# A change to a kernel

A Trainium2 kernel in Tile. Each change is traced through the code before it is run; then its result is given, and at the end why.

## The inputs

From the reference program:

~~~python
D_MODEL = 2048
BATCH = 1
SEQ = 256
DEPTH = 1
N_MIXERS = 3
N_HEADS = 16
HEAD_DIM = D_MODEL // N_HEADS
D_FF = 4 * D_MODEL
CONV_WIDTH = 31
MOBA_BLOCK = 256
MOBA_TOPK = 3
MOBA_Q_CHUNK = 16
FOX_Q_BLOCK = 128
NORM_EPS = 1e-6
NEG_INF = -1e30
LAYER_MIXERS = tuple(i % N_MIXERS for i in range(DEPTH))
N_CONV = LAYER_MIXERS.count(0)
N_MOBA = LAYER_MIXERS.count(1)
N_FOX = LAYER_MIXERS.count(2)
HEAD_DIM_2 = 128
N_HEADS_A = D_MODEL // 256
N_KV_A = max(1, N_HEADS_A // 4)
N_HEADS_B = D_MODEL // 256
GRID_W = 64
NA_ROWS = 8
NA_COLS = 16
Q_BLOCK = 128
ROPE_THETA = 10000.0
ROPE_AXIS_DIM = HEAD_DIM_2 // 2
D_FF_2 = -(-(8 * D_MODEL) // (3 * 256)) * 256
IN_SPLITS = (
    N_HEADS_A * HEAD_DIM_2,
    N_KV_A * HEAD_DIM_2,
    N_KV_A * HEAD_DIM_2,
    N_HEADS_B * HEAD_DIM_2,
    N_HEADS_B * HEAD_DIM_2,
    N_HEADS_B * HEAD_DIM_2,
    D_MODEL,
    D_MODEL,
)
D_IN = sum(IN_SPLITS)
_drawn_inputs = setup_inputs
def setup_inputs(seed=0):
    out = dict(first_inputs(seed))
    for name, value in second_inputs(seed + 1).items():
        if name != "x":
            out[name + "_2"] = value
    return out
def setup_inputs(seed=0):
    import zlib
    import numpy as np
    out = dict(_drawn_inputs(seed))
    spreads = {}
    factors = {'norm1_g': 4.596,
     'norm2_g': 3.33,
     'conv_b_in': 4.764,
     'conv_ln_g': 4.229,
     'conv_ln_b': 4.739,
     'conv_b_out': 2.927,
     'b_ada_2': 5.749,
     'norm1_w_2': 8.0,
     'q_norm_w_2': 8.0,
     'k_norm_w_2': 8.0,
     'nat_rpb_2': 51.242,
     'norm2_w_2': 6.909,
     'conv_dw_b': 3.667}
    for name, (base, spread) in spreads.items():
        noise = np.random.default_rng([zlib.crc32(name.encode()), seed]).standard_normal(out[name].shape)
        drawn = base * np.exp(spread * noise) if base else spread * noise
        out[name] = jnp.asarray(drawn.astype(out[name].dtype))
    for name, factor in factors.items():
        out[name] = (out[name] * factor).astype(out[name].dtype)
    return out
~~~

## The kernel

This version passes the check below.

~~~python
import math
from contextlib import ExitStack
import numpy as np
import concourse.bass as bass
import concourse.tile as tile
from concourse import mybir
F32 = mybir.dt.float32
F32R = mybir.dt.float32r
AF = mybir.ActivationFunctionType
ALU = mybir.AluOpType
AX = mybir.AxisListType
P = 128
D = 2048
KB = D // P
S = 256
HD = 128
GRID_W = 64
NA_ROWS = 8
NA_COLS = 16
CONV_W = 31
D_FF = 8192
D_FF2 = 5632
EPS = 1e-6
SCALE = HD ** -0.5
FF_GROUPS = (16, 14, 14)
AHEAD = 1
CONV_PACE = 1.1
QKV_ORDER = [8, 9, 10, 11, *range(8)] + [b + i for i in range(8) for b in (12, 20, 28)]
_VEC = [
    ("c", 16), ("c_2", 16), ("norm1_g", 16), ("norm2_g", 16), ("mod_b", 96),
    ("conv_b_in", 32), ("conv_dw_b", 16), ("conv_ln_g", 16), ("conv_ln_b", 16),
    ("conv_b_out", 16), ("norm1_w_2", 16), ("norm2_w_2", 16), ("b_ada_2", 96),
    ("final_w_2", 16), ("q_norm_w_2", 1), ("k_norm_w_2", 1), ("conv_dw_w", 16 * CONV_W),
]
VOFF = {}
_o = 0
for _n, _w in _VEC:
    VOFF[_n] = _o
    _o += _w
NVEC = _o
C_COS, C_SIN, C_ROT, C_FLIP, C_ID, C_MASK, NCONST = 0, 256, 512, 640, 768, 896, 960
class Builder:
    def __init__(self, ctx, tc, a):
        self.tc, self.nc, self.a = tc, tc.nc, a
        pool = lambda n, b, **k: ctx.enter_context(tc.tile_pool(name=n, bufs=b, **k))
        self.big = pool("big", 1)
        self.wp = pool("wp", 4)
        self.sp = pool("sp", 4)
        self.tp = pool("tp", 8)
        self.ps = pool("ps", 5, space=bass.MemoryType.PSUM)
        self.n = 0
        self.jobs = []
        self.rate = self.due = 0.0
        self.stages = []
        self.plan, self.ahead = self.weights(), []
    def nm(self, s):
        self.n += 1
        return f"{s}_{self.n}"
    def t1(self, w=S):
        return self.tp.tile([P, w], F32, tag="t1", name=self.nm("t1"))
    def t2(self):
        return self.tp.tile([P, 2, S], F32, tag="t2", bufs=2, name=self.nm("t2"))
    def small(self, w=16):
        return self.tp.tile([P, w], F32, tag="sm", bufs=4, name=self.nm("sm"))
    def keep(self, shape, name):
        return self.big.tile(shape, F32, tag=name, name=name)
    def mmps(self):
        return self.ps.tile([P, 2 * S], F32, tag="mm", name=self.nm("mm"))
    def aux(self):
        return self.ps.tile([P, 2 * S], F32, tag="aux", bufs=3, name=self.nm("aux"))
    def vec(self, name, i=0, n=1):
        o = VOFF[name] + i
        return self.vecs[:, o:o + n]
    def split(self, hi, lo, src):
        self.nc.scalar.copy(hi, src)
        self.nc.vector.tensor_tensor(out=lo, in0=src, in1=hi, op=ALU.subtract)
    def weights(self):
        a = self.a
        out = []
        for j in range(16):
            out += [(a["conv_in"][16 + j], 16, False), (a["conv_in"][j], 16)]
        out += [(a["conv_out"][j], 16) for j in range(16)]
        for g in range(4):
            out += [(a["w1"][g * 16 + j], 16) for j in range(16)]
            out += [(a["w2"][j][:, g * D:(g + 1) * D], 16) for j in range(16)]
        out += [(a["win"][b], 16) for b in QKV_ORDER]
        out += [(a["win"][b], 16) for b in (36, 52)]
        for j in range(16):
            if j < 15:
                out += [(a["win"][b + j + 1], 16) for b in (36, 52)]
            out.append((a["oab"][j], 16))
        out += [(a["wout"][j], 16) for j in range(16)]
        f0 = 0
        for n in FF_GROUPS:
            out += [((a["wg"] if j % 2 == 0 else a["wu"])[f0 + j // 2], 16) for j in range(2 * n)]
            out += [(a["wd"][j][:, f0 * P:(f0 + n) * P], n) for j in range(16)]
            f0 += n
        return out
    def take(self):
        while self.plan and len(self.ahead) <= AHEAD:
            self.ahead.append(self.load_w(*self.plan.pop(0)))
        return self.ahead.pop(0)
    def load_w(self, src, nk=16, parted=True):
        w = self.wp.tile([P, nk, P], F32, tag="wf", name=self.nm("wf"))
        self.nc.sync.dma_start(out=w, in_=src.rearrange("p (k c) -> p k c", c=P))
        if not parted:
            return w
        parts = []
        for k0 in range(0, nk, 8):
            n = min(8, nk - k0)
            wh = self.sp.tile([P, n, P], F32R, tag="wh", name=self.nm("wh"))
            wl = self.sp.tile([P, n, P], F32R, tag="wl", name=self.nm("wl"))
            self.split(wh, wl, w[:, k0:k0 + n, :])
            parts.append((wh, wl))
        return parts
    def mm(self, ps, w, k, x, first, last):
        wh, wl = w[k // 8]
        h, l = wh[:, k % 8, :], wl[:, k % 8, :]
        full = x.rearrange("p a t -> p (a t)")
        def main():
            self.nc.tensor.matmul(ps, lhsT=h, rhs=full, start=first, stop=last, skip_group_check=True)
        def corr():
            self.nc.tensor.matmul(ps[:, :S], lhsT=l, rhs=x[:, 0, :], start=False, stop=False, skip_group_check=True)
        if last:
            corr()
            main()
        else:
            main()
            corr()
    def mm_group(self, ws, x, ks, xs=None):
        xs = xs or ks
        pss = [self.mmps() for _ in ws]
        for i, (k, kx) in enumerate(zip(ks, xs)):
            for ps, w in zip(pss, ws):
                self.mm(ps, w, k, x[:, kx], i == 0, i == len(ks) - 1)
        return pss
    def linear(self, n, x, nk, evict, step=None, lead=3):
        j = 0
        while j < n:
            g = lead if j == 0 else 1
            g = min(g, n - j)
            ws = [self.take() for i in range(g)]
            pss = self.mm_group(ws, x, list(range(nk)))
            for i in range(g):
                evict(j + i, pss[i])
                if step:
                    step()
            j += g
    def total(self, ps, bias=None, out=None):
        nc = self.nc
        tb = self.t1()
        s = self.t1() if out is None else out
        if bias is None:
            nc.scalar.copy(tb, ps[:, S:])
        else:
            nc.scalar.activation(tb, ps[:, S:], AF.Identity, bias=bias)
        nc.vector.tensor_tensor(out=s, in0=ps[:, :S], in1=tb, op=ALU.add)
        return s
    def mod_part(self, src, part, cvec, bias, out):
        nc = self.nc
        H = D // 2
        red = self.small()
        for half in range(2):
            acc = self.wp.tile([P, H], F32, tag="acc", bufs=1, name=self.nm("acc"))
            c0 = part * D + half * H
            for k in range(0, KB, 2):
                w = self.wp.tile([P, 2, H], F32, tag="wf", name=self.nm("wm"))
                nc.sync.dma_start(out=w, in_=src[k * P:(k + 2) * P, c0:c0 + H].rearrange("(k p) c -> p k c", p=P))
                for i in range(2):
                    if k + i == 0:
                        nc.vector.tensor_scalar_mul(acc, w[:, 0], cvec[:, 0:1])
                    else:
                        nc.vector.scalar_tensor_tensor(out=acc, in0=w[:, i], scalar=cvec[:, k + i:k + i + 1], in1=acc,
                                                       op0=ALU.mult, op1=ALU.add)
                yield
            for g in range(2):
                tr = self.aux()
                for j in range(4):
                    nc.tensor.transpose(tr[:, j * P:(j + 1) * P], acc[:, (4 * g + j) * P:(4 * g + j + 1) * P],
                                        self.ident)
                nc.vector.tensor_reduce(out=red[:, 8 * half + 4 * g:8 * half + 4 * g + 4],
                                        in_=tr.rearrange("p (j k) -> p j k", k=P), op=ALU.add, axis=AX.X)
        nc.vector.tensor_add(out=out, in0=red, in1=bias)
        yield
    def mod_part_pe(self, src, part, cpad, bias, out):
        nc = self.nc
        row = self.aux()
        for k in range(KB):
            w = self.wp.tile([P, D], F32, tag="wf", name=self.nm("wm"))
            nc.sync.dma_start(out=w, in_=src[k * P:(k + 1) * P, part * D:(part + 1) * D])
            for j in range(4):
                nc.tensor.matmul(row[32 * j:32 * j + 32, :], lhsT=cpad[:, k], rhs=w[:, j * 512:(j + 1) * 512],
                                 start=(k == 0), stop=(k == KB - 1), skip_group_check=True)
            yield
        rows = self.t2().rearrange("p a t -> p (a t)")
        nc.scalar.copy(rows, row)
        tr = self.aux()
        for b in range(4):
            nc.tensor.transpose(tr[:, b * P:(b + 1) * P], rows[:, b * P:(b + 1) * P], self.ident)
        nc.vector.tensor_tensor(out=out.rearrange("p (j b) -> p j b", j=4),
                                in0=tr.rearrange("p (b j c) -> p j b c", b=4, j=4)[:, :, :, 0],
                                in1=bias.rearrange("p (j b) -> p j b", j=4), op=ALU.add)
        yield
    def run(self, gen):
        for _ in gen:
            pass
    def pace(self, rate):
        self.rate = rate
    def step(self, n=None):
        self.due += self.rate if n is None else n
        while self.due >= 1 and self.jobs:
            self.due -= 1
            while self.jobs:
                try:
                    next(self.jobs[0])
                    break
                except StopIteration:
                    self.jobs.pop(0)
        if not self.jobs:
            self.due = 0.0
    def flush(self):
        while self.jobs:
            self.step(1)
    def advance(self):
        for g in list(self.stages):
            try:
                next(g)
            except StopIteration:
                self.stages.remove(g)
    def rstd(self, ps, out=None):
        nc = self.nc
        v, y, t = self.t1(), self.t1(), self.t1()
        nc.scalar.activation(y, ps, AF.Sqrt, bias=self.eps)
        nc.vector.tensor_scalar_add(v, ps, EPS)
        nc.vector.reciprocal(y, y)
        nc.vector.tensor_tensor(out=t, in0=y, in1=y, op=ALU.mult)
        nc.vector.scalar_tensor_tensor(out=t, in0=t, scalar=-0.5, in1=v, op0=ALU.mult, op1=ALU.mult)
        r = self.t1() if out is None else out
        nc.vector.scalar_tensor_tensor(out=r, in0=t, scalar=1.5, in1=y, op0=ALU.add, op1=ALU.mult)
        return r
    def warm_sqrt(self, src):
        d = self.small(1)
        self.nc.scalar.activation(d, src, AF.Sqrt, scale=0.0, bias=self.eps)
    def sq_into(self, ps, src, first, last, ones=None):
        sq = self.t1()
        self.nc.scalar.activation(sq, src, AF.Square)
        self.nc.tensor.matmul(ps, lhsT=self.ones_d if ones is None else ones, rhs=sq, start=first, stop=last)
    def norm_to(self, dst, ps, a, b):
        nc = self.nc
        r = self.rstd(ps)
        for kb in range(KB):
            h = self.t1()
            nc.vector.tensor_tensor(out=h, in0=self.x[:, kb], in1=r, op=ALU.mult)
            h2 = self.t1()
            nc.scalar.activation(h2, h, AF.Identity, scale=a[:, kb:kb + 1], bias=b[:, kb:kb + 1])
            self.split(dst[:, kb, 0], dst[:, kb, 1], h2)
    def gain(self, name, sc, g):
        t = self.keep([P, 16], name)
        self.nc.vector.scalar_tensor_tensor(out=t, in0=sc, scalar=1.0, in1=g, op0=ALU.add, op1=ALU.mult)
        return t
    def actHL(self, tag):
        return self.big.tile([P, KB, 2, S], F32R, tag=tag, name=self.nm(tag))
    def head_norm_rope(self, q, w):
        nc = self.nc
        ps = self.aux()
        self.sq_into(ps[:, :S], q, True, True, ones=self.ones_h)
        r = self.rstd(ps[:, :S])
        nc.vector.scalar_tensor_tensor(out=q, in0=q, scalar=w, in1=r, op0=ALU.mult, op1=ALU.mult)
        yield
        yield
        rot = self.aux()
        nc.tensor.matmul(rot[:, :S], lhsT=self.rot, rhs=q, start=True, stop=True)
        ta, tb = self.t1(), self.t1()
        nc.vector.tensor_tensor(out=ta, in0=q, in1=self.cos, op=ALU.mult)
        nc.vector.tensor_tensor(out=tb, in0=rot[:, :S], in1=self.sin, op=ALU.mult)
        nc.vector.tensor_tensor(out=q, in0=ta, in1=tb, op=ALU.add)
    def tokens_first(self, v, out):
        nc = self.nc
        tr = self.aux()
        for kb in range(2):
            nc.tensor.transpose(tr[:, kb * P:(kb + 1) * P], v[:, kb * P:(kb + 1) * P], self.ident)
        nc.scalar.copy(out, tr[:, :S])
    def attend(self, q, k, v, dst, bias=None):
        nc = self.nc
        sc = self.aux()
        for b in range(2):
            nc.tensor.matmul(sc[:, b * S:(b + 1) * S], lhsT=q[:, b * P:(b + 1) * P], rhs=k,
                             start=(b == 0), stop=(b == 1), skip_group_check=True)
        p = self.t2()
        m, l = self.small(2), self.small(2)
        if bias is None:
            src = sc.rearrange("p (b k) -> p b k", b=2)
            scale = SCALE
        else:
            src = p
            scale = 1.0
            for b in range(2):
                nc.vector.scalar_tensor_tensor(out=p[:, b], in0=sc[:, b * S:(b + 1) * S], scalar=SCALE, in1=bias[b],
                                               op0=ALU.mult, op1=ALU.add)
        nc.vector.tensor_reduce(out=m, in_=src, op=ALU.max, axis=AX.X)
        nc.vector.tensor_scalar_mul(m, m, -scale)
        for b in range(2):
            nc.scalar.activation(p[:, b], src[:, b], AF.Exp, scale=scale, bias=m[:, b:b + 1],
                                 accum_out=l[:, b:b + 1])
        nc.vector.reciprocal(l, l)
        for b in range(2):
            nc.vector.tensor_scalar_mul(p[:, b], p[:, b], l[:, b:b + 1])
        yield
        yield
        tr = self.aux()
        for kb in range(2):
            for b in range(2):
                nc.tensor.transpose(tr[:, kb * S + b * P:kb * S + (b + 1) * P], p[:, b, kb * P:(kb + 1) * P], self.ident)
        pt = self.t2()
        nc.scalar.copy(pt.rearrange("p a t -> p (a t)"), tr)
        yield
        o = self.aux()
        for kb in range(2):
            nc.tensor.matmul(o[:, :S], lhsT=v[:, kb * P:(kb + 1) * P], rhs=pt[:, kb], start=(kb == 0), stop=(kb == 1))
        self.split(dst[:, 0], dst[:, 1], o[:, :S])
    def build(self):
        nc, a = self.nc, self.a
        vecs = self.vecs = self.keep([P, NVEC], "vecs")
        nc.sync.dma_start(out=vecs, in_=a["vecs"])
        const = self.keep([P, NCONST], "const")
        nc.sync.dma_start(out=const, in_=a["const"])
        self.cos, self.sin = const[:, C_COS:C_COS + S], const[:, C_SIN:C_SIN + S]
        self.rot, self.flip = const[:, C_ROT:C_ROT + P], const[:, C_FLIP:C_FLIP + P]
        self.ident = const[:, C_ID:C_ID + P]
        mask = const[:, C_MASK:C_MASK + GRID_W]
        self.ones_d = self.keep([P, P], "ones_d")
        nc.vector.memset(self.ones_d, 1.0 / D)
        self.eps = self.keep([P, 1], "eps")
        nc.vector.memset(self.eps, EPS)
        self.ones_h = self.keep([P, P], "ones_h")
        nc.vector.memset(self.ones_h, 1.0 / HD)
        x = self.x = self.keep([P, KB, S], "x")
        nc.sync.dma_start(out=x, in_=a["xT"].rearrange("p (k t) -> p k t", t=S))
        sc = self.keep([P, 32], "silu_c")
        nc.scalar.activation(sc, vecs[:, 0:32], AF.Silu)
        mods = self.keep([P, 192], "mods")
        mod = lambda b, i: mods[:, b * 96 + i * 16:b * 96 + (i + 1) * 16]
        co = self.big.tile([P, KB * S + KB * 32], F32, tag="m", name="co")
        cpad = co[:, KB * S:].rearrange("p (k c) -> p k c", c=32)
        co = co[:, :KB * S].rearrange("p (k t) -> p k t", t=S)
        nc.vector.memset(cpad, 0.0)
        nc.vector.tensor_copy(cpad[:, :, 0:1], sc[:, 0:16].unsqueeze(2))
        def mod_job_pe(i):
            return self.mod_part_pe(a["mod_w"], i, cpad, self.vec("mod_b", i * 16, 16), mod(0, i))
        def mod_job(b, i):
            return self.mod_part(a["mod_w"] if b == 0 else a["w_ada"], i, sc[:, b * 16:(b + 1) * 16],
                                 self.vec("mod_b" if b == 0 else "b_ada_2", i * 16, 16), mod(b, i))
        SH1, SC1, G1, SH2, SC2, G2 = range(6)
        st = self.aux()
        for kb in range(KB):
            self.sq_into(st[:, :S], x[:, kb], kb == 0, kb == KB - 1)
        xn = self.big.tile([P, KB, S], F32, tag="uHL", name="xn")
        r = self.rstd(st[:, :S])
        for kb in range(KB):
            nc.vector.tensor_tensor(out=xn[:, kb], in0=x[:, kb], in1=r, op=ALU.mult)
        self.run(mod_job_pe(SC1))
        self.run(mod_job_pe(SH1))
        a1 = self.gain("a1", mod(0, SC1), self.vec("norm1_g", 0, 16))
        h = self.actHL("hHL")
        for kb in range(KB):
            nc.scalar.activation(xn[:, kb], xn[:, kb], AF.Identity, scale=a1[:, kb:kb + 1],
                                 bias=mod(0, SH1)[:, kb:kb + 1])
            self.split(h[:, kb, 0], h[:, kb, 1], xn[:, kb])
        self.jobs = [mod_job_pe(G1), mod_job_pe(SC2), mod_job_pe(SH2)]
        self.pace(CONV_PACE)
        mean = self.aux()
        def conv_block(i, u):
            dst = co[:, i]
            w = lambda j: self.vec("conv_dw_w", i * CONV_W + j)
            nc.vector.tensor_scalar(out=dst, in0=u, scalar1=w(CONV_W - 1), scalar2=self.vec("conv_dw_b", i),
                                    op0=ALU.mult, op1=ALU.add)
            for j in range(CONV_W - 2, -1, -1):
                s = CONV_W - 1 - j
                nc.vector.scalar_tensor_tensor(out=dst[:, s:], in0=u[:, :S - s], scalar=w(j), in1=dst[:, s:],
                                               op0=ALU.mult, op1=ALU.add)
            nc.tensor.matmul(mean[:, :S], lhsT=self.ones_d, rhs=dst, start=(i == 0), stop=(i == KB - 1))
        for i in range(KB):
            w = self.take()
            ps = self.mmps()
            for k in range(KB):
                nc.tensor.matmul(ps[:, :S], lhsT=w[:, k], rhs=xn[:, k], start=(k == 0), stop=(k == KB - 1))
            sg = self.t1()
            nc.scalar.activation(sg, ps[:, :S], AF.Sigmoid, bias=self.vec("conv_b_in", i + 16))
            self.step()
            ps = self.mm_group([self.take()], h, list(range(KB)))[0]
            s = self.total(ps, bias=self.vec("conv_b_in", i))
            u = self.tp.tile([P, S], F32, tag="u", bufs=2, name=self.nm("u"))
            nc.vector.tensor_tensor(out=u, in0=s, in1=sg, op=ALU.mult)
            self.step()
            conv_block(i, u)
        self.warm_sqrt(sg[:, 0:1])
        mu = self.t1()
        nc.scalar.copy(mu, mean[:, :S])
        var = self.aux()
        for kb in range(KB):
            nc.vector.tensor_tensor(out=co[:, kb], in0=co[:, kb], in1=mu, op=ALU.subtract)
            self.sq_into(var[:, :S], co[:, kb], kb == 0, kb == KB - 1)
        r = self.rstd(var[:, :S])
        self.flush()
        s = self.actHL("uHL")
        for kb in range(KB):
            nc.vector.tensor_tensor(out=co[:, kb], in0=co[:, kb], in1=r, op=ALU.mult)
            t = self.t1()
            nc.scalar.activation(t, co[:, kb], AF.Silu, scale=self.vec("conv_ln_g", kb),
                                 bias=self.vec("conv_ln_b", kb))
            self.split(s[:, kb, 0], s[:, kb, 1], t)
        def residual(j, ps, g, bias=None, stat=None):
            t = self.total(ps, bias)
            nc.vector.scalar_tensor_tensor(out=x[:, j], in0=t, scalar=g[:, j:j + 1], in1=x[:, j],
                                           op0=ALU.mult, op1=ALU.add)
            if stat is not None:
                self.sq_into(stat, x[:, j], j == 0, j == KB - 1)
        g1 = self.keep([P, 16], "g1")
        nc.vector.tensor_scalar_add(g1, mod(0, G1), 1.0)
        st = self.aux()
        self.linear(16, s, KB,
                    lambda j, ps: residual(j, ps, g1, self.vec("conv_b_out", j), st[:, :S]))
        a2 = self.gain("a2", mod(0, SC2), self.vec("norm2_g", 0, 16))
        h = self.actHL("hHL")
        self.norm_to(h, st[:, :S], a2, mod(0, SH2))
        self.jobs = [mod_job(0, G2)] + [mod_job(1, i) for i in (SC1, SH1, G1)]
        self.pace(17 / 16)
        g2 = self.keep([P, 16], "g2")
        st = self.aux()
        for g in range(4):
            u = self.actHL("uHL")
            def ev_up(j, ps, u=u):
                t, r, v = self.total(ps), self.t1(), self.t1()
                nc.scalar.activation(r, t, AF.Relu)
                nc.scalar.activation(v, r, AF.Square)
                self.split(u[:, j, 0], u[:, j, 1], v)
            self.linear(16, h, KB, ev_up, step=self.step,
                        lead=3 if g == 0 else 1)
            if g == 0:
                self.pace(0.47)
                nc.vector.tensor_scalar_add(g2, mod(0, G2), 1.0)
            last = g == 3
            self.linear(16, u, KB,
                        lambda j, ps, last=last: residual(j, ps, g2, None, st[:, :S] if last else None),
                        step=self.step, lead=1)
        self.flush()
        a3 = self.gain("a3", mod(1, SC1), self.vec("norm1_w_2", 0, 16))
        h = self.actHL("hHL")
        self.norm_to(h, st[:, :S], a3, mod(1, SH1))
        NB = 8 * 6 * GRID_W
        att = self.big.tile([P, NB + 19 * S], F32, tag="m", name="att")
        bias = att[:, :NB].rearrange("p (h i c) -> p h i c", h=8, i=6)
        rows = att[:, NB:].rearrange("p (n t) -> p n t", t=S)
        kv, qg, vr = rows[:, 0:4], rows[:, 4:12], rows[:, 16:19]
        qk = rows[:, 12:16].rearrange("p (i n) t -> p i n t", n=2)
        rpb = a["rpb"]
        def build_bias():
            for hh in range(8):
                raw = self.t2().rearrange("p a t -> p (a t)")[:, :6 * GRID_W]
                for rl in range(2):
                    src = bass.AP(tensor=rpb.tensor, offset=(hh * 15 + 5 - rl) * 127, ap=[[1, 64], [127, 6], [1, 64]])
                    nc.sync.dma_start(out=raw[rl * 64:(rl + 1) * 64].rearrange("p (i c) -> p i c", i=6), in_=src)
                yield
                ps = self.aux()
                nc.tensor.matmul(ps[:, :6 * GRID_W], lhsT=self.flip, rhs=raw, start=True, stop=True)
                nc.vector.tensor_tensor(out=bias[:, hh], in0=ps[:, :6 * GRID_W].rearrange("p (i c) -> p i c", i=6),
                                        in1=mask.unsqueeze(1).to_broadcast([P, 6, GRID_W]), op=ALU.add)
        y = self.actHL("uHL")
        self.stages = [build_bias()]
        def value(t, out):
            self.tokens_first(t, out)
            yield
        def gqa(i):
            yield from self.attend(qg[:, i], kv[:, i // 4], kv[:, 2 + i // 4], y[:, i])
        def nat(t, i):
            v = vr[:, i % 3]
            self.tokens_first(t, v)
            bb = bias[:, i].rearrange("p i c -> p (i c)")
            yield from self.attend(qk[:, i % 2, 0], qk[:, i % 2, 1], v, y[:, 8 + i],
                                   bias=(bb[:, 2 * GRID_W:6 * GRID_W], bb[:, :4 * GRID_W]))
        def ev_qkv(j, ps):
            blk = QKV_ORDER[j]
            new = None
            if blk < 10:
                t = qg[:, blk] if blk < 8 else kv[:, blk - 8]
                self.total(ps, out=t)
                new = self.head_norm_rope(t, self.vec("q_norm_w_2" if blk < 8 else "k_norm_w_2"))
            elif blk < 12:
                new = value(self.total(ps), kv[:, blk - 8])
            elif blk < 28:
                n, i = (blk - 12) // 8, (blk - 12) % 8
                self.total(ps, out=qk[:, i % 2, n])
                if n:
                    new = gqa(i)
            else:
                new = nat(self.total(ps), blk - 28)
            self.advance()
            if new is not None:
                self.stages.append(new)
        self.jobs = [mod_job(1, SC2), mod_job(1, SH2)]
        self.pace(0.4)
        self.linear(len(QKV_ORDER), h, KB, ev_qkv, step=self.step)
        m = self.actHL("m")
        def gates(j):
            out = []
            for b in (36 + j, 52 + j):
                g = self.t1()
                nc.scalar.activation(g, self.total(self.mm_group([self.take()], h, list(range(16)))[0]),
                                     AF.Tanh, scale=0.5)
                out.append(g)
                self.advance()
            return out
        nxt = gates(0)
        for j in range(16):
            sa, sb = nxt
            if j < 15:
                nxt = gates(j + 1)
            while self.stages:
                self.advance()
            w = self.take()
            oa = self.total(self.mm_group([w], y, list(range(8)))[0])
            nc.vector.scalar_tensor_tensor(out=sa, in0=sa, scalar=1.0, in1=oa, op0=ALU.add, op1=ALU.mult)
            ob = self.total(self.mm_group([w], y, list(range(8, 16)))[0])
            nc.vector.scalar_tensor_tensor(out=sb, in0=sb, scalar=1.0, in1=ob, op0=ALU.add, op1=ALU.mult)
            nc.vector.tensor_tensor(out=sa, in0=sa, in1=sb, op=ALU.add)
            nc.scalar.mul(m[:, j, 0], sa, 0.5)
            nc.vector.scalar_tensor_tensor(out=m[:, j, 1], in0=sa, scalar=0.5, in1=m[:, j, 0],
                                           op0=ALU.mult, op1=ALU.subtract)
            self.step(1.2)
        self.flush()
        self.warm_sqrt(sb[:, 0:1])
        st = self.aux()
        self.linear(16, m, KB,
                    lambda j, ps: residual(j, ps, mod(1, G1), None, st[:, :S]), lead=1)
        a4 = self.gain("a4", mod(1, SC2), self.vec("norm2_w_2", 0, 16))
        h = self.actHL("hHL")
        self.norm_to(h, st[:, :S], a4, mod(1, SH2))
        self.jobs = [mod_job(1, G2)]
        self.pace(0.6)
        st = self.aux()
        f0 = 0
        for gi, n in enumerate(FF_GROUPS):
            u = self.actHL("uHL")
            tmp = {}
            def ev_ff(j, ps, u=u, tmp=tmp):
                t = self.total(ps)
                if j % 2 == 0:
                    g = self.t1()
                    nc.scalar.activation(g, t, AF.Silu)
                    tmp[j] = g
                else:
                    g = tmp.pop(j - 1)
                    v = self.t1()
                    nc.vector.tensor_tensor(out=v, in0=t, in1=g, op=ALU.mult)
                    self.split(u[:, j // 2, 0], u[:, j // 2, 1], v)
            self.linear(2 * n, h, KB, ev_ff,
                        step=self.step, lead=3 if gi == 0 else 1)
            last = gi == 2
            if last:
                self.warm_sqrt(u[:, n - 1, 0, 0:1])
            self.linear(16, u, n,
                        lambda j, ps, last=last: residual(j, ps, mod(1, G2), None, st[:, :S] if last else None),
                        lead=1)
            f0 += n
        r = self.rstd(st[:, :S])
        out = a["out"].rearrange("p (k t) -> p k t", t=S)
        for kb in range(KB):
            nc.vector.scalar_tensor_tensor(out=x[:, kb], in0=x[:, kb], scalar=self.vec("final_w_2", kb), in1=r,
                                           op0=ALU.mult, op1=ALU.mult)
            if kb % 4 == 3:
                nc.sync.dma_start(out=out[:, kb - 3:kb + 1], in_=x[:, kb - 3:kb + 1])
def _constants():
    f = np.float32
    t = np.arange(S)
    inv = (f(10000.0) ** (-np.arange(0, 64, 2, dtype=f) / f(64))).astype(f)
    ang = np.concatenate([(t // GRID_W).astype(f)[:, None] * inv, (t % GRID_W).astype(f)[:, None] * inv], axis=1)
    c = np.zeros((P, NCONST), f)
    c[:, C_COS:C_COS + S] = np.repeat(np.cos(ang).T, 2, axis=0)
    c[:, C_SIN:C_SIN + S] = np.repeat(np.sin(ang).T, 2, axis=0)
    for i in range(HD // 2):
        c[2 * i + 1, C_ROT + 2 * i] = -1.0
        c[2 * i, C_ROT + 2 * i + 1] = 1.0
    for r in range(2):
        for i in range(GRID_W):
            c[r * GRID_W + GRID_W - 1 - i, C_FLIP + r * GRID_W + i] = 1.0
    c[:, C_ID:C_ID + P] = np.eye(P, dtype=f)
    col = np.arange(P) % GRID_W
    cs = np.clip(col - NA_COLS // 2, 0, GRID_W - NA_COLS)[:, None]
    kc = np.arange(GRID_W)[None]
    c[:, C_MASK:C_MASK + GRID_W] = np.where((kc >= cs) & (kc < cs + NA_COLS), 0.0, -1e30)
    return c
def _blocks(w):
    k, n = w.shape
    return np.ascontiguousarray(w.reshape(k // P, P, n // P, P).transpose(2, 1, 0, 3)).reshape(n // P, P, k)
def _layout(i):
    i = {k: np.asarray(v) for k, v in i.items()}
    cols = []
    for name, w in _VEC:
        v = i[name]
        if name == "conv_dw_w":
            v = v[0].reshape(CONV_W, KB, P).transpose(2, 1, 0).reshape(P, -1)
        else:
            v = v.reshape(w, P).T
        cols.append(v)
    return {
        "vecs": np.ascontiguousarray(np.concatenate(cols, axis=1)),
        "const": _constants(),
        "xT": np.ascontiguousarray(i["x"][0].reshape(S, KB, P).transpose(2, 1, 0)).reshape(P, KB * S),
        "rpb": np.pad(i["nat_rpb_2"][0], ((0, 0), (0, 0), (48, 48))),
        "mod_w": np.ascontiguousarray(i["mod_w"][0]),
        "w_ada": np.ascontiguousarray(i["w_ada_2"][0]),
        "conv_in": _blocks(i["conv_w_in"][0]),
        "conv_out": _blocks(i["conv_w_out"][0]),
        "w1": _blocks(i["mlp_w1"][0]),
        "w2": _blocks(i["mlp_w2"][0]),
        "win": _blocks(i["w_in_2"][0]),
        "oab": np.concatenate([_blocks(i["w_oa_2"][0]), _blocks(i["w_ob_2"][0])], axis=2),
        "wout": _blocks(i["w_out_2"][0]),
        "wg": _blocks(i["w_ffn_gate_2"][0]),
        "wu": _blocks(i["w_ffn_up_2"][0]),
        "wd": _blocks(i["w_ffn_down_2"][0]),
    }
def kernel(**inputs):
    import concourse.bacc as bacc
    from concourse.bass_utils import run_bass_kernel_spmd
    arrays = _layout(inputs)
    nc = bacc.Bacc("TRN2", target_bir_lowering=False, num_devices=1)
    a = {}
    for name, arr in arrays.items():
        a[name] = nc.dram_tensor(f"in_{name}_dram", arr.shape, mybir.dt.from_np(arr.dtype), kind="ExternalInput").ap()
    a["out"] = nc.dram_tensor("out_0_dram", (P, KB * S), F32, kind="ExternalOutput").ap()
    with tile.TileContext(nc) as tc, ExitStack() as ctx:
        Builder(ctx, tc, a).build()
    r = run_bass_kernel_spmd(nc, [{f"in_{n}_dram": v for n, v in arrays.items()}], core_ids=[0])
    o = np.asarray(r.results[0]["out_0_dram"])
    return np.ascontiguousarray(o.reshape(P, KB, S).transpose(2, 1, 0)).reshape(1, S, D)
~~~

## The check

Each version is built for the chip and then run in the instruction-level simulator with its race detector on. The run must end, and the outputs must be finite and agree with the reference within bounds. A version can fail by a data race, a semaphore race, a deadlock, NaN or inf, wrong values, a read of memory that it has not written, or a refusal by the build. The simulator fills memory that was never written with NaN and refuses most reads of bytes that still belong to an earlier tile. Tile gives a tile its slot at its first write; tiles of one tag take their slots in the order in which the code first writes them, while other ready work may be reordered; a deadlock over slots is found when the kernel is built.

## Change 1, to the kernel above

~~~diff
--- before.py
+++ after.py
@@ -25,6 +25,9 @@
 FF_GROUPS = (16, 14, 14)
 AHEAD = 1
 CONV_PACE = 1.1
+NATIVE = tuple(range(16))
+PE_CONV = (14, 15)
+NDIAG = 28
 QKV_ORDER = [8, 9, 10, 11, *range(8)] + [b + i for i in range(8) for b in (12, 20, 28)]
 _VEC = [
     ("c", 16), ("c_2", 16), ("norm1_g", 16), ("norm2_g", 16), ("mod_b", 96),
@@ -52,6 +55,7 @@
         self.jobs = []
         self.rate = self.due = 0.0
         self.stages = []
+        self.ndiag = 0
         self.plan, self.ahead = self.weights(), []
     def nm(self, s):
         self.n += 1
@@ -78,7 +82,7 @@
         a = self.a
         out = []
         for j in range(16):
-            out += [(a["conv_in"][16 + j], 16, False), (a["conv_in"][j], 16)]
+            out += [(a["conv_in"][16 + j], 16, j not in NATIVE), (a["conv_in"][j], 16)]
         out += [(a["conv_out"][j], 16) for j in range(16)]
         for g in range(4):
             out += [(a["w1"][g * 16 + j], 16) for j in range(16)]
@@ -204,8 +208,8 @@
     def run(self, gen):
         for _ in gen:
             pass
-    def pace(self, rate):
-        self.rate = rate
+    def pace(self, rate, wait=0):
+        self.rate, self.due = rate, -wait * rate
     def step(self, n=None):
         self.due += self.rate if n is None else n
         while self.due >= 1 and self.jobs:
@@ -230,17 +234,30 @@
     def rstd(self, ps, out=None):
         nc = self.nc
         v, y, t = self.t1(), self.t1(), self.t1()
-        nc.scalar.activation(y, ps, AF.Sqrt, bias=self.eps)
+        nc.scalar.activation(y, ps, AF.Abs_reciprocal_sqrt, bias=self.eps)
         nc.vector.tensor_scalar_add(v, ps, EPS)
-        nc.vector.reciprocal(y, y)
         nc.vector.tensor_tensor(out=t, in0=y, in1=y, op=ALU.mult)
         nc.vector.scalar_tensor_tensor(out=t, in0=t, scalar=-0.5, in1=v, op0=ALU.mult, op1=ALU.mult)
         r = self.t1() if out is None else out
         nc.vector.scalar_tensor_tensor(out=r, in0=t, scalar=1.5, in1=y, op0=ALU.add, op1=ALU.mult)
         return r
-    def warm_sqrt(self, src):
+    def warm_rsqrt(self, src):
         d = self.small(1)
-        self.nc.scalar.activation(d, src, AF.Sqrt, scale=0.0, bias=self.eps)
+        self.nc.scalar.activation(d, src, AF.Abs_reciprocal_sqrt, scale=0.0, bias=self.eps)
+    def square_sum(self, ps, src, j):
+        nc = self.nc
+        if j == 0:
+            self.sqs = self.tp.tile([P, S], F32, tag="sqs", bufs=1, name=self.nm("sqs"))
+            nc.scalar.activation(self.sqs, src, AF.Square)
+            return
+        sq = self.t1()
+        nc.scalar.activation(sq, src, AF.Square)
+        if j < KB - 1:
+            nc.vector.tensor_tensor(out=self.sqs, in0=self.sqs, in1=sq, op=ALU.add)
+        if j == KB - 2:
+            nc.tensor.matmul(ps, lhsT=self.ones_d, rhs=self.sqs, start=True, stop=False)
+        if j == KB - 1:
+            nc.tensor.matmul(ps, lhsT=self.ones_d, rhs=sq, start=False, stop=True)
     def sq_into(self, ps, src, first, last, ones=None):
         sq = self.t1()
         self.nc.scalar.activation(sq, src, AF.Square)
@@ -250,10 +267,11 @@
         r = self.rstd(ps)
         for kb in range(KB):
             h = self.t1()
-            nc.vector.tensor_tensor(out=h, in0=self.x[:, kb], in1=r, op=ALU.mult)
-            h2 = self.t1()
-            nc.scalar.activation(h2, h, AF.Identity, scale=a[:, kb:kb + 1], bias=b[:, kb:kb + 1])
-            self.split(dst[:, kb, 0], dst[:, kb, 1], h2)
+            nc.vector.scalar_tensor_tensor(out=h, in0=self.x[:, kb], scalar=a[:, kb:kb + 1], in1=r,
+                                           op0=ALU.mult, op1=ALU.mult)
+            nc.scalar.activation(dst[:, kb, 0], h, AF.Identity, bias=b[:, kb:kb + 1])
+            nc.vector.scalar_tensor_tensor(out=dst[:, kb, 1], in0=h, scalar=b[:, kb:kb + 1], in1=dst[:, kb, 0],
+                                           op0=ALU.add, op1=ALU.subtract)
     def gain(self, name, sc, g):
         t = self.keep([P, 16], name)
         self.nc.vector.scalar_tensor_tensor(out=t, in0=sc, scalar=1.0, in1=g, op0=ALU.add, op1=ALU.mult)
@@ -340,8 +358,9 @@
         nc.scalar.activation(sc, vecs[:, 0:32], AF.Silu)
         mods = self.keep([P, 192], "mods")
         mod = lambda b, i: mods[:, b * 96 + i * 16:b * 96 + (i + 1) * 16]
-        co = self.big.tile([P, KB * S + KB * 32], F32, tag="m", name="co")
-        cpad = co[:, KB * S:].rearrange("p (k c) -> p k c", c=32)
+        co = self.big.tile([P, KB * S + KB * 32 + NDIAG * P], F32, tag="m", name="co")
+        diag = co[:, KB * S + KB * 32:].rearrange("p (n c) -> p n c", c=P)
+        cpad = co[:, KB * S:KB * S + KB * 32].rearrange("p (k c) -> p k c", c=32)
         co = co[:, :KB * S].rearrange("p (k t) -> p k t", t=S)
         nc.vector.memset(cpad, 0.0)
         nc.vector.tensor_copy(cpad[:, :, 0:1], sc[:, 0:16].unsqueeze(2))
@@ -353,7 +372,7 @@
         SH1, SC1, G1, SH2, SC2, G2 = range(6)
         st = self.aux()
         for kb in range(KB):
-            self.sq_into(st[:, :S], x[:, kb], kb == 0, kb == KB - 1)
+            self.square_sum(st[:, :S], x[:, kb], kb)
         xn = self.big.tile([P, KB, S], F32, tag="uHL", name="xn")
         r = self.rstd(st[:, :S])
         for kb in range(KB):
@@ -372,6 +391,18 @@
         def conv_block(i, u):
             dst = co[:, i]
             w = lambda j: self.vec("conv_dw_w", i * CONV_W + j)
+            if i in PE_CONV:
+                acc = self.mmps()
+                for j in range(CONV_W - 1, -1, -1):
+                    s = CONV_W - 1 - j
+                    d = diag[:, self.ndiag % NDIAG]
+                    self.ndiag += 1
+                    nc.scalar.activation(d, self.ident, AF.Identity, scale=w(j))
+                    nc.tensor.matmul(acc[:, s:S], lhsT=d, rhs=u[:, :S - s], start=(s == 0), stop=(j == 0),
+                                     skip_group_check=True)
+                nc.scalar.activation(dst, acc[:, :S], AF.Identity, bias=self.vec("conv_dw_b", i))
+                nc.tensor.matmul(mean[:, :S], lhsT=self.ones_d, rhs=dst, start=(i == 0), stop=(i == KB - 1))
+                return
             nc.vector.tensor_scalar(out=dst, in0=u, scalar1=w(CONV_W - 1), scalar2=self.vec("conv_dw_b", i),
                                     op0=ALU.mult, op1=ALU.add)
             for j in range(CONV_W - 2, -1, -1):
@@ -380,12 +411,16 @@
                                                op0=ALU.mult, op1=ALU.add)
             nc.tensor.matmul(mean[:, :S], lhsT=self.ones_d, rhs=dst, start=(i == 0), stop=(i == KB - 1))
         for i in range(KB):
-            w = self.take()
-            ps = self.mmps()
-            for k in range(KB):
-                nc.tensor.matmul(ps[:, :S], lhsT=w[:, k], rhs=xn[:, k], start=(k == 0), stop=(k == KB - 1))
             sg = self.t1()
-            nc.scalar.activation(sg, ps[:, :S], AF.Sigmoid, bias=self.vec("conv_b_in", i + 16))
+            if i in NATIVE:
+                w = self.take()
+                ps = self.mmps()
+                for k in range(KB):
+                    nc.tensor.matmul(ps[:, :S], lhsT=w[:, k], rhs=xn[:, k], start=(k == 0), stop=(k == KB - 1))
+                nc.scalar.activation(sg, ps[:, :S], AF.Sigmoid, bias=self.vec("conv_b_in", i + 16))
+            else:
+                s = self.total(self.mm_group([self.take()], h, list(range(KB)))[0])
+                nc.scalar.activation(sg, s, AF.Sigmoid, bias=self.vec("conv_b_in", i + 16))
             self.step()
             ps = self.mm_group([self.take()], h, list(range(KB)))[0]
             s = self.total(ps, bias=self.vec("conv_b_in", i))
@@ -393,13 +428,13 @@
             nc.vector.tensor_tensor(out=u, in0=s, in1=sg, op=ALU.mult)
             self.step()
             conv_block(i, u)
-        self.warm_sqrt(sg[:, 0:1])
+        self.warm_rsqrt(sg[:, 0:1])
         mu = self.t1()
         nc.scalar.copy(mu, mean[:, :S])
         var = self.aux()
         for kb in range(KB):
             nc.vector.tensor_tensor(out=co[:, kb], in0=co[:, kb], in1=mu, op=ALU.subtract)
-            self.sq_into(var[:, :S], co[:, kb], kb == 0, kb == KB - 1)
+            self.square_sum(var[:, :S], co[:, kb], kb)
         r = self.rstd(var[:, :S])
         self.flush()
         s = self.actHL("uHL")
@@ -410,11 +445,19 @@
                                  bias=self.vec("conv_ln_b", kb))
             self.split(s[:, kb, 0], s[:, kb, 1], t)
         def residual(j, ps, g, bias=None, stat=None):
+            if stat is not None and j == KB - 1 and bias is None:
+                t = self.t1()
+                nc.vector.scalar_tensor_tensor(out=t, in0=ps[:, S:], scalar=g[:, j:j + 1], in1=x[:, j],
+                                               op0=ALU.mult, op1=ALU.add)
+                nc.vector.scalar_tensor_tensor(out=x[:, j], in0=ps[:, :S], scalar=g[:, j:j + 1], in1=t,
+                                               op0=ALU.mult, op1=ALU.add)
+                self.square_sum(stat, x[:, j], j)
+                return
             t = self.total(ps, bias)
             nc.vector.scalar_tensor_tensor(out=x[:, j], in0=t, scalar=g[:, j:j + 1], in1=x[:, j],
                                            op0=ALU.mult, op1=ALU.add)
             if stat is not None:
-                self.sq_into(stat, x[:, j], j == 0, j == KB - 1)
+                self.square_sum(stat, x[:, j], j)
         g1 = self.keep([P, 16], "g1")
         nc.vector.tensor_scalar_add(g1, mod(0, G1), 1.0)
         st = self.aux()
@@ -424,7 +467,7 @@
         h = self.actHL("hHL")
         self.norm_to(h, st[:, :S], a2, mod(0, SH2))
         self.jobs = [mod_job(0, G2)] + [mod_job(1, i) for i in (SC1, SH1, G1)]
-        self.pace(17 / 16)
+        self.pace(17 / 11, 4)
         g2 = self.keep([P, 16], "g2")
         st = self.aux()
         for g in range(4):
@@ -437,6 +480,9 @@
             self.linear(16, h, KB, ev_up, step=self.step,
                         lead=3 if g == 0 else 1)
             if g == 0:
+                while len(self.jobs) > 3:
+                    self.due = 0.0
+                    self.step(1)
                 self.pace(0.47)
                 nc.vector.tensor_scalar_add(g2, mod(0, G2), 1.0)
             last = g == 3
@@ -498,7 +544,7 @@
             if new is not None:
                 self.stages.append(new)
         self.jobs = [mod_job(1, SC2), mod_job(1, SH2)]
-        self.pace(0.4)
+        self.pace(0.1)
         self.linear(len(QKV_ORDER), h, KB, ev_qkv, step=self.step)
         m = self.actHL("m")
         def gates(j):
@@ -526,9 +572,9 @@
             nc.scalar.mul(m[:, j, 0], sa, 0.5)
             nc.vector.scalar_tensor_tensor(out=m[:, j, 1], in0=sa, scalar=0.5, in1=m[:, j, 0],
                                            op0=ALU.mult, op1=ALU.subtract)
-            self.step(1.2)
+            self.step(1.9)
         self.flush()
-        self.warm_sqrt(sb[:, 0:1])
+        self.warm_rsqrt(sb[:, 0:1])
         st = self.aux()
         self.linear(16, m, KB,
                     lambda j, ps: residual(j, ps, mod(1, G1), None, st[:, :S]), lead=1)
@@ -536,7 +582,7 @@
         h = self.actHL("hHL")
         self.norm_to(h, st[:, :S], a4, mod(1, SH2))
         self.jobs = [mod_job(1, G2)]
-        self.pace(0.6)
+        self.pace(0.65, 4)
         st = self.aux()
         f0 = 0
         for gi, n in enumerate(FF_GROUPS):
@@ -555,9 +601,10 @@
                     self.split(u[:, j // 2, 0], u[:, j // 2, 1], v)
             self.linear(2 * n, h, KB, ev_ff,
                         step=self.step, lead=3 if gi == 0 else 1)
+            self.flush()
             last = gi == 2
             if last:
-                self.warm_sqrt(u[:, n - 1, 0, 0:1])
+                self.warm_rsqrt(u[:, n - 1, 0, 0:1])
             self.linear(16, u, n,
                         lambda j, ps, last=last: residual(j, ps, mod(1, G2), None, st[:, :S] if last else None),
                         lead=1)
~~~

### Trace

1. Hunks in order.
 - Constants `NATIVE`, `PE_CONV`, `NDIAG`, and a counter `self.ndiag`.
 - `weights()`: the third field becomes `j not in NATIVE`.
 - `pace` resets `due` to `-wait * rate`.
 - `rstd` takes `AF.Abs_reciprocal_sqrt` and drops the reciprocal; `warm_rsqrt` replaces `warm_sqrt`.
 - `square_sum` is new: tag `sqs`, `bufs=1`, with two matmuls in place of sixteen.
 - `norm_to` fuses the gain and drops `h2`.
 - `co` grows by 28·128 floats for `diag`.
 - `conv_block` gains a PE path for i = 14, 15, with an `mm` bank.
 - The gate half of the conv loop branches on `NATIVE`.
 - `residual` gets a j = 15 path.
 - Job rates change, with a drain loop at g = 0 and a `flush` in the FFN.

2. Weight plan. `NATIVE` is 0..15, so `j not in NATIVE` is False for every j and the tuples equal the old ones. The `else` branch never runs. `sg` is named before the matmuls but still first written by the Sigmoid. Closed.

3. Space. `co` is 4096 + 512 + 3584 = 8192 floats, 32768 B. Tag `m` already holds `actHL("m")`, 16·2·256 = 8192 floats, so that slot does not grow. `sqs` adds 1024 B.
 - `big`: vecs 898 floats padded to 3616, const 3840, ones 1024, eps 32, x 16384, silu 128, mods 768, m/uHL/hHL 98304, and six 64 B gains 384: 124480.
 - `wp`: 32768 + 4096 = 36864. `sp`: 32768.
 - `tp`: 8192 + 4096 + 256 + 2048 + 1024 = 15616.
 - The sum is 209728 B. The Trainium skill's SBUF page gives about 208 KiB usable, 212992 B. About 3264 B remain, so it fits.

4. `rstd`. Is the Newton step still right? `y` is about (v)^-1/2 directly, with `v = ps + EPS`. Then t = y², t = -0.5·t·v, r = (t + 1.5)·y, the usual refinement. Input is a mean square plus 1e-6, positive, so abs is harmless. The warm call gives about 1000, finite, and nobody reads `d`. Is the function legal? The skill's ScalarE page warns of `Rsqrt` and `Reciprocal` by name; this is another member, and the page does not list its accuracy or support. A residual doubt stays there; table error is squared by the refinement.

5. `square_sum`. j = 0 writes `sqs` whole. j = 1..14 add `sq`. At j = 14, after the add, the matmul with `start=True, stop=False` sends the sum of 15 blocks. j = 15 skips the add and its matmul adds the last square. All 16 blocks count once. Both operands are F32, and `st` has its own bank, so no other start clears its bits between 14 and 15.
 Can `bufs=1` lock? The uses are x, var, conv_out, MLP g = 3, wout and last FFN. Each ends its reads at j = 14, before the next first write in code order, and no read of an old one follows. No cycle.

6. Late first write of `st` and `var`. The `aux` slot is now taken at j = 14 instead of j = 0. In the conv loop, `mean` and a job's `row` are held, leaving a third slot. `var` takes it; `mean` is freed by the `mu` copy. During the flush, `row`, then `tr`, rotate with `var`, whose readers in `rstd` are already written. In MLP g = 3 only job transposes share the tag, each read by its reduce at once. Holding `st` for less time adds no wait.

7. `norm_to`. h = x·a·r; `dst[:,kb,0]` = round(h + b), `dst[:,kb,1]` = (h + b) − hi. These are the same hi and lo parts. `STT` with an F32R output and in1 follows legal SBUF operands; a [P,1] scalar comes from the same memory. `a` and `b` start at partition 0. Closed by `op0=ALU.add, op1=ALU.subtract`.

8. PE convolution, i = 14. First trip j = 30: s = 0, d = diag slot 0 = ident·w(30) per row, matmul `acc[:, 0:256]` with start. Lhs is diagonal, so transposition is immaterial and row p gets w_p·u_p. Middle j = 15: s = 15, `acc[:, 15:256]` gets u[0:241], 241 columns on both sides. Last j = 0: s = 30, 226 columns, stop. The first matmul set the written bits for columns 0..255, so later ones add, as the skill's PSUM page states for a matmul without `first_mm`. The bias comes from `conv_dw_b` on the copy to `dst`, matching the vector path.

9. Diag reuse. Two blocks use 62 diagonals over 28 slots. Slot 0 is rewritten by use 28 at j = 2 while the matmul of use 0 may be pending? It is the same tile and overlapping bytes, so Tile records the write-after-read and generates the wait. Use 0's matmul needs only its own diagonal, written before it, `u` and `acc`, so no cycle arises. Each diagonal is written whole, 128 columns, before its read.
 `cpad` is now bounded `KB*S:KB*S+KB*32`, disjoint from `diag`. One `mm` bank of five is taken, and the previous `ps` has already been consumed by `total`. `u` has two slots and is released after the thirty-first matmul. `mean` still receives start at i = 0 and stop at i = 15, since the early `return` follows its own mean matmul.

10. `residual` at j = 15 without bias. t = ps_hi-half·g + x, then x = ps[:, :S]·g + t. That equals x + g·(sum). Each instruction has one PSUM tensor input, as the PSUM page demands. Conv_out has a bias and keeps the old path. Closed by `bias is None`.

11. Jobs. `mod_part` yields 17 times and is popped on the eighteenth pull. MLP g = 0: due starts at −68/11; 16 steps end near 18.5 units, so G2 is complete; otherwise the `while len(self.jobs) > 3` loop finishes it, as each pass sets due to 1 and pulls once. Then `g2` reads `mod(0, G2)` after its write. The other three have 112·0.47 = 52.6 units and the flush before `a3`. SC2 and SH2 get 36·0.1 + 16·1.9 = 34 units, then `flush` before `a4`. FFN G2 gets 28·0.65 = 18.2 and a flush before the first down projection. A negative `due` in `flush` only costs extra trips. No moved read precedes its writer.

12. Slots for job weights. Up to two pulls per step load `wf` with four slots. Each job tile is consumed by vector work on `acc`, whose previous half needs only `aux` slots for transposes; in the gate loop `stages` is already empty when `step(1.9)` runs. No cycle appears.

13. Weighing. No wrong value, race or lock was found. The riskiest new access is the rewriting of `diag` slots, closed by the tracked dependency on `d = diag[:, self.ndiag % NDIAG]` within one tile. Remaining doubts are the support of `Abs_reciprocal_sqrt` and the 3 KiB of spare SBUF. The forecast is a pass.

Verdict before the run: it passes the check (chance of passing: 87 in 100).

### Result

The version passed the check.

## Why change 1 passed

A near version read memory that it had not written, or went out of bounds:

~~~text
RuntimeError: Attempt to read data for sbuf tensor mods_84 (id: 13) accessed memory that's uninitialized
~~~

From that version to this one:

~~~diff
--- before.py
+++ after.py
@@ -583,5 +583,5 @@
         self.norm_to(h, st[:, :S], a4, mod(1, SH2))
         self.jobs = [mod_job(1, G2)]
-        self.pace(0.6, 4)
+        self.pace(0.65, 4)
         st = self.aux()
         f0 = 0
@@ -602,4 +602,5 @@
             self.linear(2 * n, h, KB, ev_ff,
                         step=self.step, lead=3 if gi == 0 else 1)
+            self.flush()
             last = gi == 2
             if last:
~~~

The place most easily broken is the last modulation part. `residual(j, ps, mod(1, G2), ...)` in the first down projection reads a slice of `mods` that only the job `mod_job(1, G2)` writes, and that `linear` call has no `step`.

`mod_part` yields 16 times in its weight loops. `tensor_add(out=out, ...)` runs on the 17th pull. The first up/gate `linear` gives 32 steps.

In the near version `pace(0.6, 4)` starts `due` at -2.4, so 32 steps end at 16.8: 16 pulls, one short. The residual was traced with its slice unwritten. The message names `mods_84` but not the slice; by the lines that differ it is very likely G2.

Here `pace(0.65, 4)` starts at -2.6 and ends at 18.2: 18 pulls, and the write falls in step 31. `self.flush()` before the down projection then guarantees the finished job whatever the rate. By this count either edit alone would do; neither alone was run.

The deciding rule, that a read of unwritten SBUF is refused, comes from the message; the counts come from the code. The kernel before the change had no wait: 0.6 · 32 = 19.2, which was enough.

The trace in hindsight. The forecast was right. Step 11 decided it: "28·0.65 = 18.2" is (32 − 4) · 0.65, above the 17 pulls needed, and it names the flush before the first down projection. It did not single this place out; step 13 ranked the `diag` reuse first.

Step 12 is false in "Each job tile is consumed by vector work on `acc`": the `mod_part_pe` jobs G1, SC2 and SH2 feed theirs to `nc.tensor.matmul` as `rhs`. No lock followed.

The pass settles that the build and simulator accept `Abs_reciprocal_sqrt` within the bounds and that the space fits. Its accuracy on a chip is not run.

To carry over. When a change adds a start delay or a new rate to a paced background job, count its pulls against the pull that writes the result, before the first reader; a flush placed before that reader removes the dependence on the count.
